# A change to a kernel

A Trainium2 kernel in Tile. Each change is traced through the code before it is run; then its result is given, and at the end why.

## The inputs

From the reference program:

~~~python
D_MODEL = 1024
BATCH = 1
SEQ = 2048
DEPTH = 1
MEM_LEN = 256
RMS_EPS = 1e-6
RW_HEADS = 8
RW_HEAD_DIM = 64
RW_WIDTH = RW_HEADS * RW_HEAD_DIM
DECAY_LORA = 64
AAA_LORA = 64
LNX_EPS = 64e-5
L2_EPS = 1e-12
SW_HEADS = 8
SW_KV_HEADS = 2
SW_GROUP = SW_HEADS // SW_KV_HEADS
SW_HEAD_DIM = 64
SW_WIDTH = SW_HEADS * SW_HEAD_DIM
SW_KV_WIDTH = SW_KV_HEADS * SW_HEAD_DIM
WINDOW = 128
BLOCK = 128
ROPE_THETA = 10000.0
NEG_INF = -1e30
X_HEADS = 4
X_HEAD_DIM = 128
X_WIDTH = X_HEADS * X_HEAD_DIM
N_BRANCHES = 3
IN_SPLITS = (RW_WIDTH, RW_WIDTH, RW_WIDTH, DECAY_LORA, AAA_LORA, RW_WIDTH,
             SW_WIDTH, SW_KV_WIDTH, SW_KV_WIDTH, SW_WIDTH,
             X_WIDTH, X_WIDTH,
             N_BRANCHES * D_MODEL)
IN_WIDTH = sum(IN_SPLITS)
kernel_name = 'hybrid_rwkv7_swa_sink_memxattn_gated'
~~~

The reference program's inputs, by name, type and shape:

~~~text
x: float32 [1, 2048, 1024]
mem: float32 [1, 256, 1024]
positions: int32 [1, 2048]
norm_g: float32 [1, 1024]
mem_norm_g: float32 [1, 1024]
w_in: float32 [1, 1024, 7552]
mu_rkv: float32 [1, 3, 512]
mu_wa: float32 [1, 2, 64]
w0: float32 [1, 512]
w2: float32 [1, 64, 512]
a0: float32 [1, 512]
a2: float32 [1, 64, 512]
k_k: float32 [1, 512]
k_a: float32 [1, 512]
r_k: float32 [1, 8, 64]
lnx_g: float32 [1, 512]
lnx_b: float32 [1, 512]
q_norm_g: float32 [1, 64]
k_norm_g: float32 [1, 64]
sinks: float32 [1, 8]
xq_norm_g: float32 [1, 128]
xk_norm_g: float32 [1, 128]
w_mem_kv: float32 [1, 1024, 1024]
w_proj_a: float32 [1, 512, 1024]
w_proj_b: float32 [1, 512, 1024]
w_proj_c: float32 [1, 512, 1024]
w_out: float32 [1, 1024, 1024]
~~~

## The kernel

This version passes the check below. Parts that the changes do not touch are left out, as marked.

~~~python
import math
from contextlib import ExitStack
import numpy as np
import concourse.bass as bass
import concourse.tile as tile
from concourse import mybir
F32 = mybir.dt.float32
F32R = mybir.dt.float32r
BF16 = mybir.dt.bfloat16
I32 = mybir.dt.int32
AF = mybir.ActivationFunctionType
ALU = mybir.AluOpType
AX = mybir.AxisListType
PSUM = bass.MemoryType.PSUM
T, D, M = 2048, 1024, 256
TB = 512
NG = 12
NRT = 6
C = 64
NC_ = TB // C
EPS = 1e-6
DEC = 0.5 * math.exp(-0.5)
B_R, B_K, B_V, B_WA, B_ZA, B_Q, B_SK, B_SV, B_ZB, B_XQ, B_ZC, B_G = 0, 4, 8, 12, 13, 17, 21, 22, 23, 27, 31, 35
PV = {}
_n = 0
for _name, _w in (("norm_g", 8), ("mem_norm_g", 8), ("mu_r", 4), ("mu_k", 4), ("mu_v", 4), ("mu_wa", 1),
                  ("w0", 4), ("a0", 4), ("k_k", 4), ("k_a", 4), ("r_k", 4), ("lnx_g", 4), ("lnx_b", 4),
                  ("q_g", 1), ("k_g", 1), ("xq_g", 1), ("xk_g", 1)):
    PV[_name] = (_n, _w)
    _n += _w
NPV = _n
LAT = {"PE": 200, "DVE": 45, "ACT": 35, "POOL": 80, "SP": 30}
NAMES = {mybir.EngineType.PE: "PE", mybir.EngineType.DVE: "DVE", mybir.EngineType.Activation: "ACT",
         mybir.EngineType.Pool: "POOL", mybir.EngineType.SP: "SP"}
class Step:
    def __init__(self, ins, masks):
        self.ins, self.eng = ins, NAMES[ins.engine]
        self.reads, self.writes = ([self.region(a.bass_ap, masks) for a in aps if getattr(a, "bass_ap", None) is not None]
                                   for aps in (ins.ins, ins.outs))
        self.reads, self.writes = ([r for r in l if r] for l in (self.reads, self.writes))
        self.before, self.after, self.opens, self.end = set(), [], [], None
        self.bytes = 512 * self.n((self.writes + self.reads)[0]) if self.is_dma() else 0
        getattr(self, "cost_" + ("SP" if self.bytes else self.eng))()
    def is_dma(self):
        return isinstance(self.ins, mybir.InstDMA)
    @staticmethod
    def region(ap, masks):
# ... lines 48 to 53 left out
        key = dims, ap.offset, row
        if key not in masks:
            p, f = divmod(ap.offset, row)
            m = 1 << f
            for st, n in reversed(dims[1:]):
                if st:
                    m = sum(m << st * i for i in range(n)) if st * n < 4096 else -1
            masks[key] = sum(1 << q for q in range(p // 32, (p + dims[0][1] - 1) // 32 + 1)), m
        return (t.name, *masks[key], dims, False, ap.dtype)
    def n(self, r):
        return math.prod(d[1] for d in r[3][1:])
    def cost_PE(self):
        out, mov, w = self.writes[0], *self.reads[:2]
        n = self.n(out)
        self.tile = tuple(128 if r[3][0][1] > 64 else 64 if r[3][0][1] > 32 else 32 for r in (mov, out))
        self.dense = mov[5] == F32R
        if self.dense:
            self.busy = 14 + 0.424 * n
        elif self.ins.is_transpose:
            self.busy = 108 if self.tile[0] == 128 else 55
        elif self.tile[1] == 128:
            self.busy = 223 + max(0, n - 128) * 1.7 if self.tile[0] == 128 else 175 + max(0, n - 128) * 0.9
        else:
            self.busy = max(58, 0.86 * n)
        self.dur = max(270, self.busy + 160)
    def cost_ACT(self):
        r = self.reads[0]
        self.dur = (170 if r[4] else 206) + 0.83 * self.n(r) + 90 * (len(self.reads) - 1 + len(self.writes) - 1)
        self.busy = self.dur - 85
    def cost_DVE(self):
        r, two = self.reads[0] if self.reads else self.writes[0], sum(self.n(x) > 1 for x in self.reads) > 1
        slow = two or r[4] or type(self.ins).__name__ not in ("InstTensorScalarPtr", "InstTensorCopy", "InstMemset")
        self.dur = 155 + (1.05 if slow else 0.53) * self.n(r) + 30 * (len(self.reads) - 1)
        self.busy = max(60, self.dur - 85)
    def cost_POOL(self):
        n = self.n(self.writes[0])
        two = len(self.reads) > 1
        self.dur = (1300 if n > 256 else 900 if n > 64 else 450 + 150 * n) if two else 180 + 0.8 * n
        self.busy = self.dur + 80
    def cost_SP(self):
        self.dur, self.busy = 2200, 420
def steps(instructions, manual, ahead=1000):
    out, masks, seen, byname, opener = [], {}, {}, {}, {}
    for ins in instructions:
        if isinstance(ins, mybir.BassTilePoolBoundary):
            continue
        s = Step(ins, masks)
        for rs, w in ((s.reads, False), (s.writes, True)):
            for name, parts, words, _, psum, _ in rs:
                s.before |= {q for q, w2, p2, m2 in seen.get(name, ()) if (w or w2 or psum) and q is not s and p2 & parts and m2 & words}
        for name, parts, words, *_ in s.reads:
            seen.setdefault(name, []).append((s, False, parts, words))
# ... lines 106 to 113 left out
        s.rank = len(out)
# ... lines 115 to 123 left out
    def __init__(self, bufs):
        self.free, self.queue = [None] * bufs, []
def lay_out(tc, todo):
# ... lines 127 to 144 left out
    def seen_by(s, b):
        if b.eng == s.eng:
            return 0 if s.eng == "PE" else b.end + 30
        return b.end + LAT[s.eng]
    def room(s):
        at = 0.0
        for name in s.opens:
            t = tags[source[name]]
            if t.queue[heads[source[name]]] != name or not t.free:
                return None
            old = t.free[0]
            if old:
                at = max([at] + [seen_by(s, b) for b in last[old].values()])
        return at
    def offer(s):
        at = room(s)
        if at is None:
            parked.add(s)
            ready[s.eng].pop(s, None)
        else:
            parked.discard(s)
            ready[s.eng][s] = max([at] + [seen_by(s, b) for b in s.before])
    last = {name: {} for name in users}
    for s in todo:
        if not missing[s]:
            offer(s)
    tile, fp32, wires = (128, 128), False, 0
    for _ in todo:
        best = None
        for e, rs in ready.items():
            if rs:
                at = max(clock[e], min(rs.values()))
                if best is None or at < best[0]:
                    best = at, e
        at, e = best
        can = [s for s, t in ready[e].items() if t <= at]
        s = min(can, key=lambda s: s.rank)
        if e == "PE":
            s = min(can, key=lambda s: (s.dense, fp32 and s.tile != tile, s.rank))
            if s.tile != tile:
                at += 95
            clock[e] = at + s.busy
            if s.dense and fp32:
                clock[e] += 95
            elif s.tile != tile and s.tile[1] < 128:
                clock[e] += 49
            tile, fp32 = s.tile, not s.dense
        else:
            clock[e] = at + s.busy
        s.end = at + s.dur
        if s.bytes:
            wires = s.end = max(wires, s.end) + s.bytes / 330
        del ready[e][s]
        orders[e].append(s)
        again = set()
        for name in s.opens:
# ... lines 201 to 219 left out
def order(tc, manual):
    orders = lay_out(tc, steps(list(tc.nc.cur_bb.bb.instructions), manual))
    how = mybir.DependencyInfo(mybir.DependencyClass.NoSync, mybir.DependencyReason.DATA)
    for l in orders.values():
        for a, b in zip(l, l[1:]):
            tc.add_manual_dep(b.ins, a.ins.name, how, reason="order")
def build(tc, A, nsb=4):
    nc = tc.nc
    es = ExitStack()
    V, S, G, PE = nc.vector, nc.scalar, nc.gpsimd, nc.tensor
    def pool(name, bufs, **kw):
        return es.enter_context(tc.tile_pool(name=name, bufs=bufs, **kw))
    fp = pool("fp", 1)
    hp = pool("hp", 1)
    wp = pool("wp", 8)
    rp = pool("rp", 1)
    yp = pool("yp", 4)
    mp = pool("mp", 9)
    gp_ = pool("gp", NG)
    bp = pool("bp", 1)
    cp = pool("cp", 1)
    xp = pool("xp", 1)
    def g2(dt=F32, shape=(128, TB)):
        return gp_.tile(list(shape), dt, name="g2")
    ps = pool("ps", 1, space=PSUM)
    def mm_ps():
        return ps.tile([128, 512], F32, name="mm", bufs=2)
    def rw_ps():
        return ps.tile([128, 512], F32, name="rw", bufs=2)
    def s_ps():
        return ps.tile([128, 512], F32, name="as_", bufs=2)
    def o_ps():
        return ps.tile([128, 512], F32, name="oo", bufs=1)
    manual = {}
    def behind(later, earlier, done=False):
        manual.setdefault(later.ins.name, []).append(earlier.ins.name)
        tc.add_manual_dep(later.ins, earlier.ins.name, mybir.DependencyInfo(
            mybir.DependencyClass.Sync if done else mybir.DependencyClass.NoSync, mybir.DependencyReason.DATA), reason="order")
    def const(name, shape, src=None):
        t = (bp if name == "ident" else fp if name == "eye32" else cp).tile(shape, F32, name="c_" + name)
        nc.sync.dma_start(t, A[name] if src is None else src)
        return t
# ... lines 262 to 266 left out
    ident = const("ident", [128, 128])
    pv = const("pv", [128, NPV])
    x0 = []
    for h in (0, 2):
        x0.append([])
        for i in (h, h + 1):
            x0[-1].append([])
            for u in range(2):
                xt = g2() if h else rp.tile([128, TB], F32, name="rt", bufs=NRT)
# ... lines 276 to 278 left out
    bones = const("bones", [128, 2])
    ropec = const("ropec", [128, 2])
    nsink = const("sinks", [128, 8])
    gmask = cp.tile([128, 128], BF16, name="gmask")
    amask = bp.tile([128, 256], BF16, name="amask")
    def pcol(name, i=0):
        o, w = PV[name]
        return pv[:, o + i:o + i + 1]
    def pcols(name):
        o, w = PV[name]
        return pv[:, o:o + w]
    dv = fp.tile([128, 64], F32, name="dv")
    DV = {}
    def derive(name, w):
        o = sum(x[1] for x in DV.values())
        DV[name] = (o, w)
        return dv[:, o:o + w]
    def dcol(name, i=0):
        return dv[:, DV[name][0] + i:DV[name][0] + i + 1]
    for nm in ("mu_r", "mu_k", "mu_v", "mu_wa"):
# ... lines 299 to 304 left out
    smask = bp.tile([128, TB], BF16, name="smask")
    G.memset(smask, 1.0)
    G.memset(smask.rearrange("p (c t) -> p c t", t=C)[:, :, 0], 0.0)
    mhalf = cp.tile([128, 32], F32, name="mhalf")
    G.memset(mhalf, -0.5)
    def rpow(out, in_, add, scale=1.0):
        if scale == 1.0:
            G.tensor_scalar(out, in_, add, None, op0=ALU.add)
        else:
            G.tensor_scalar(out, in_, scale, add, op0=ALU.mult, op1=ALU.add)
        n = out.shape[-1]
        G.tensor_tensor(out, out, mhalf[:, :n], op=ALU.pow)
    dp = pool("dp", 1, space=bass.MemoryType.DRAM)
    kept = {}
    def wblock(src, key=None):
        w = wp.tile([128, 2, 512], F32R, name="whl")
        if key in kept:
            nc.sync.dma_start(w.bitcast(F32), kept[key])
            return w[:, 0], w[:, 1]
        raw = wp.tile([128, 512], F32, name="whl")
        nc.sync.dma_start(raw, src)
        S.activation(w[:, 0], raw, AF.Copy)
        V.tensor_tensor(w[:, 1], raw, w[:, 0].bitcast(F32), op=ALU.subtract)
        if key is not None and nsb > 1:
            kept[key] = dp.tile([128, 2, 512], F32, name=f"k{len(kept)}")
            nc.sync.dma_start(kept[key], w.bitcast(F32))
        return w[:, 0], w[:, 1]
    def wtiles(src, k, key=None):
        for b in range(2):
            hi, lo = (t.rearrange("p (k c) -> p k c", k=k // 2) for t in wblock(src[:, b * 512:(b + 1) * 512], key and key + (b,)))
            for j in range(k // 2):
                yield hi[:, j], lo[:, j]
    def gemm3(out, pairs):
        n = len(pairs)
        for i, ((lh, ll), (rh, rl)) in enumerate(pairs):
            PE.matmul(out, lh, rh, start=i == 0, stop=False)
            PE.matmul(out, lh, rl, start=False, stop=False)
            PE.matmul(out, ll, rh, start=False, stop=i == n - 1)
    def norm_T(src_rows, ntile, g, hi, lo, ahead=None):
        ss = xp.tile([128, 4, 2], F32, name="ss", bufs=2)
        rs = xp.tile([128, 4], F32, name="rs", bufs=2)
        def load(h):
            xs = []
            for i in (h, h + 1):
                xs.append([tmp(), tmp()])
                for u in range(2):
                    nc.scalar.dma_start(xs[-1][u], src_rows(i)[:, u * 512:(u + 1) * 512])
            return xs
        for h in range(0, ntile, 2):
            xs = ahead[h // 2] if ahead else load(h)
            for i, xt in zip((h, h + 1), xs):
                for u in range(2):
                    sq = rp.tile([128, 512], BF16, name="ibc", bufs=2)
                    if ahead and u:
                        V.tensor_tensor_reduce(sq, xt[u], xt[u], 1.0, 0.0, ALU.mult, ALU.add, ss[:, i, u:u + 1])
                    else:
                        S.activation(sq, xt[u], AF.Square, accum_out=ss[:, i, u:u + 1])
            V.tensor_tensor(rs[:, h:h + 2], ss[:, h:h + 2, 0], ss[:, h:h + 2, 1], op=ALU.add)
            rpow(rs[:, h:h + 2], rs[:, h:h + 2], EPS, 1.0 / D)
            for i, xt in zip((h, h + 1), xs):
                for u in range(2):
                    V.tensor_scalar(xt[u], xt[u], rs[:, i:i + 1], None, op0=ALU.mult)
            for k in range(0, 8, 2):
                pt = (s_ps if ahead and k % 4 else rw_ps)().rearrange("p (k t) -> p k t", k=2)
                for kk in range(2):
                    for i, xt in enumerate(xs):
                        PE.transpose(pt[:, kk, i * 128:(i + 1) * 128], xt[k // 4][:, (k + kk) % 4 * 128:(k + kk) % 4 * 128 + 128], ident)
                for kk in range(2):
                    o = slice(h * 128, (h + 2) * 128)
                    a, b = (t[(k + kk) // 2][:, (k + kk) % 2, o] if isinstance(t, list) else t[:, k + kk, o] for t in (hi, lo))
                    S.activation(a, pt[:, kk, :256], AF.Copy, scale=g[:, k + kk:k + kk + 1])
                    V.scalar_tensor_tensor(b, pt[:, kk, :256], g[:, k + kk:k + kk + 1], a.bitcast(F32), op0=ALU.mult, op1=ALU.subtract)
    def proj(blk, hT, n=TB):
        o = mm_ps()
        gemm3(o[:, :n], [(w, (hT[0][:, k, :n], hT[1][:, k, :n])) for k, w in enumerate(wtiles(A["w_in"][blk], 8, ("in", blk)))])
        return o
    def tok_stat(sq, nh, ntile, out):
        rhs = bones if nh == 2 else ones1
        for i in range(ntile):
            PE.matmul(out[:, i * nh:(i + 1) * nh], sq[:, i * 128:(i + 1) * 128], rhs, start=True, stop=True)
    ones1 = cp.tile([128, 1], F32, name="ones1")
    V.memset(ones1, 1.0)
    def bcast_T(out, st, nh, ntile):
        w = 128 // nh
        rep = tmp()[:, :ntile * 128]
        V.tensor_copy(rep.rearrange("p (a b) -> p a b", b=w), st[:, :ntile * nh].unsqueeze(2).to_broadcast([128, ntile * nh, w]))
        for i in range(ntile):
            PE.transpose(out[:, i * 128:(i + 1) * 128], rep[:, i * 128:(i + 1) * 128], ident)
    cosT = bp.tile([128, TB], F32, name="cosT")
    sinT = bp.tile([128, TB], F32, name="sinT")
    def rope_tables(b):
        TWO_PI = 2 * math.pi
        parts, rest = [], TWO_PI
        for _ in range(3):
            m, e = math.frexp(rest)
            q = math.ldexp(math.floor(m * 512), e - 9)
            parts.append(q)
            rest -= q
        parts.append(float(np.float32(rest)))
# ... lines 404 to 427 left out
    HALVES = [(i + 16) % 32 for i in range(32)]
    def rope(out, u):
        sh = g2()
        V.stream_shuffle(sh, u, HALVES)
        V.tensor_tensor(u, u, cosT, op=ALU.mult)
        V.tensor_tensor(sh, sh, sinT, op=ALU.mult)
        V.tensor_tensor(out, u, sh, op=ALU.add)
    Kd = [dp.tile([128, 2, M], F32, name=f"mk{h}") for h in range(4)]
    Vd = dp.tile([128, 2, 512], F32, name="mv")
    def hT_tiles():
        return (hp.tile([128, 8, TB], F32R, name="hH"), hp.tile([128, 8, TB], F32R, name="hL"))
    def mem_norm():
        m4 = [[mp.tile([128, 2, M], F32R, name="mB") for _ in range(4)] for _ in range(2)]
        norm_T(None, 2, pcols("mem_norm_g"), *m4, ahead=[mem0])
        return [[t[k // 2][:, k % 2] for k in range(8)] for t in m4]
    def mem_kv(mT):
        kgs, sts = {}, {}
        def keys(h):
            o = mm_ps()[:, :M]
            gemm3(o, [(w, (mT[0][k], mT[1][k])) for k, w in enumerate(wtiles(A["w_mk"][h], 8))])
            sq = g2()[:, :M]
            S.activation(sq, o, AF.Square)
            kg = g2()[:, :M]
            S.activation(kg, o, AF.Copy, scale=dcol("xg"))
            kgs[h] = sq, kg
        def stats(h):
            st = s_ps()
            tok_stat(kgs[h][0], 1, 2, st)
            rs = xp.tile([128, 8], F32, name="st8", bufs=2)
            V.tensor_copy(rs[:, :2], st[:, :2])
            rpow(rs[:, :2], rs[:, :2], EPS, 1.0 / 128)
            sts[h] = rs
        def scaled(h):
            kg = kgs[h][1]
            bc = s_ps()
            bcast_T(bc, sts[h], 1, 2)
            V.tensor_tensor(kg, kg, bc[:, :M], op=ALU.mult)
            km = rp.tile([128, 2, M], F32R, name="km", bufs=2)
            S.activation(km[:, 0], kg, AF.Copy)
            V.tensor_tensor(km[:, 1], kg, km[:, 0].bitcast(F32), op=ALU.subtract)
            nc.sync.dma_start(Kd[h], km.bitcast(F32))
        o = [o_ps(), s_ps()]
        for h in range(6):
            if h < 4:
                keys(h)
                yield 3.921
            if 1 <= h < 5:
                stats(h - 1)
            if h >= 2:
                scaled(h - 2)
            yield 1.796
            if h < 4:
                continue
            for k in range(4 * h - 16, 4 * h - 12):
                wh, wl = wblock(A["w_mv"][k])
                for i in range(2):
                    sl = slice(i * 128, (i + 1) * 128)
                    PE.matmul(o[i], mT[0][k][:, sl], wh, start=k == 0, stop=False)
                    PE.matmul(o[i], mT[0][k][:, sl], wl, start=False, stop=False)
                    PE.matmul(o[i], mT[1][k][:, sl], wh, start=False, stop=k == 7)
        for i in range(2):
            t = g2()
            S.activation(t, o[i], AF.Copy)
            nc.sync.dma_start(Vd[:, i], t)
        yield 9.836
    carry = [cp.tile([128, 13], F32, name=f"carry{i}") for i in range(2)]
    G.memset(carry[0], 0.0)
    Sst = bp.tile([128, 4, 64], F32, name="Sst")
    G.memset(Sst, 0.0)
    Pt = cp.tile([128, NC_, 65], F32, name="Pt")
    G.memset(Pt, 1.0)
    def chunks(t):
        return t.rearrange("p (c t) -> p c t", t=C)
    def shift(o, blk, mu, omu, sb, tag, bufs=1):
        t = rp.tile([128, TB], F32, name=tag, bufs=bufs)
        S.activation(t, o, AF.Copy, scale=omu)
        V.scalar_tensor_tensor(t[:, 1:], o[:, :TB - 1], mu, t[:, 1:], op0=ALU.mult, op1=ALU.add)
        V.scalar_tensor_tensor(t[:, 0:1], carry[sb % 2][:, blk:blk + 1], mu, t[:, 0:1], op0=ALU.mult, op1=ALU.add)
        V.tensor_copy(carry[1 - sb % 2][:, blk:blk + 1], o[:, TB - 1:TB])
        return t
    def tmp(tag="rt", bufs=NRT):
        return rp.tile([128, TB], F32, name=tag, bufs=bufs)
    EV, OD = slice(0, 64), slice(64, 128)
    pend = []
    def rwkv_prep(p, i, Z, sb, hT, lwla, group):
        def big(name):
            if not i:
                return rp.tile([128, NC_, 128], F32, name=name)
            t = wp.tile([128, NC_, 128], F32, name="whl")
            G.memset(t[:, 0, 0:1], 0.0)
            return t
        QE, QO, AB, BK = (big(n) for n in ("QE", "QO", "AB", "BK"))
        bk = BK.rearrange("p c (s t) -> p c s t", t=C)
        bkT = BK.rearrange("p c f -> p (c f)").rearrange("p (e c t) -> p e c t", e=2, t=C)
        kp = proj(B_K + p, hT)
        k = shift(kp, B_K + p, pcol("mu_k", p), dcol("omu_k", p), sb, "rk_")
        w2a2 = xp.tile([128, 128], F32, name="rep", bufs=2)
        nc.sync.dma_start(w2a2, A["w2a2"][:, p * 128:(p + 1) * 128])
        pw = rw_ps()
        PE.matmul(pw, w2a2[EV], lwla[EV], start=True, stop=True)
        pa = rw_ps()
        PE.matmul(pa, w2a2[OD], lwla[OD], start=True, stop=True)
        th = tmp()
        S.activation(th, pw, AF.Tanh, scale=0.5, bias=dcol("hw0", p))
        ta = tmp()
        S.activation(ta, pa, AF.Tanh, scale=0.5, bias=dcol("ha0", p))
        V.tensor_scalar(th, th, 1.0, None, op0=ALU.add)
        cum = tmp()
        V.tensor_tensor_scan(cum, smask, th, 0.0, ALU.mult, ALU.add)
        S.activation(Pt[:, :, 1:], chunks(cum), AF.Exp, scale=-DEC)
        Pl = xp.tile([128, NC_], F32, name="Pl", bufs=4)
        S.activation(Pl, Pt[:, :, C], AF.Copy)
        iP = tmp()
        S.activation(iP, cum, AF.Exp, scale=DEC)
# ... lines 542 to 545 left out
        S.activation(sq, k, AF.Square, scale=pcol("k_k", p))
        st = rw_ps()
        tok_stat(sq, 2, 4, st)
        rs = xp.tile([128, 8], F32, name="st8", bufs=2)
# ... lines 550 to 555 left out
        t1 = tmp()
        V.tensor_tensor(chunks(t1), chunks(kkh), Pt[:, :, :C], op=ALU.mult)
        for Q, h in ((QE, EV), (QO, OD)):
            V.scalar_tensor_tensor(Q[h, :, :C], chunks(t1)[h], -2.0, chunks(rs2)[h], op0=ALU.mult, op1=ALU.mult)
        t2 = tmp()
        V.scalar_tensor_tensor(t2, ta, 1.0, kkh, op0=ALU.add, op1=ALU.mult)
        for s, h in ((0, EV), (1, OD)):
            V.tensor_tensor(bk[h, :, s], chunks(t2)[h], chunks(iP)[h], op=ALU.mult)
        f = tmp()
        S.activation(f, ta, AF.Identity, scale=dcol("hk_a", p), bias=dcol("ohk_a", p))
        V.tensor_tensor(k, k, f, op=ALU.mult)
        for s, h in ((1, EV), (0, OD)):
            V.tensor_tensor(bk[h, :, s], chunks(k)[h], chunks(iP)[h], op=ALU.mult)
        rpj = proj(B_R + p, hT)
        r = shift(rpj, B_R + p, pcol("mu_r", p), dcol("omu_r", p), sb, "rr_")
        for Q, h in ((QE, EV), (QO, OD)):
            V.tensor_tensor(Q[h, :, C:], chunks(r)[h], Pt[h, :, 1:], op=ALU.mult)
        V.tensor_tensor(r, r, k, op=ALU.mult)
        yield 12
        for c0 in range(0, NC_, 4):
            two = ((QE, EV, OD), (QO, OD, EV))
            gs = [rw_ps().rearrange("p (c t) -> p c t", c=4) for _ in two]
            for c in range(4):
                for (Q, h, oh), g in zip(two, gs):
                    PE.matmul(g[:, c], BK[h, c0 + c], Q[h, c0 + c], start=True, stop=True)
            for (Q, h, oh), g in zip(two, gs):
                V.tensor_tensor(AB[h, c0:c0 + 4], g[h], gmask[h].unsqueeze(1).to_broadcast([64, 4, 128]), op=ALU.mult)
                V.tensor_tensor(Q[oh, c0:c0 + 4], g[oh], gmask[oh].unsqueeze(1).to_broadcast([64, 4, 128]), op=ALU.mult)
        Nc = rp.tile([128, NC_, 32], F32, name="Nc")
        for q in range(4):
            qs = slice(32 * q, 32 * q + 32)
            S.activation(Nc[qs], AB[qs, :, 32 * (q % 2):32 * (q % 2) + 32], AF.Copy)
        yield 6.862
        Y = rp.tile([128, NC_, 32], F32, name="Yi")
        V.tensor_copy(Y, eye32.unsqueeze(1).to_broadcast([128, NC_, 32]))
        for s in range(31):
            n = 31 - s
            bc = rp.tile([128, NC_, 32], F32, name="ibc", bufs=2)
            V.stream_shuffle(bc[:, :, :n], Nc[:, :, s + 1:], [s] * 32)
            V.tensor_tensor(bc[:, :, :n], bc[:, :, :n], Y[:, :, s:s + 1].to_broadcast([128, NC_, n]), op=ALU.mult)
            V.tensor_tensor(Y[:, :, s + 1:], Y[:, :, s + 1:], bc[:, :, :n], op=ALU.add)
        yield 18.909
        X = rp.tile([128, NC_, 32], F32, name="ibc", bufs=2)
        V.transpose(X.rearrange("p a b -> p (a b)"), Y.rearrange("p a b -> p (a b)"))
        for q in range(4):
            qs = slice(32 * q, 32 * q + 32)
            S.activation(AB[qs, :, 32 * (q % 2):32 * (q % 2) + 32], Y[qs], AF.Copy)
        vp = proj(B_V + p, hT)
        v = shift(vp, B_V + p, pcol("mu_v", p), dcol("omu_v", p), sb, "rk_")
        pks = [chunks(rw_ps()) for _ in range(2)]
        for c in range(NC_):
            for pk, h in zip(pks, (EV, OD)):
                PE.transpose(pk[:, c], BK[h, c], ident[h, h])
        for e in range(2):
            S.activation(bkT[:, e], pks[e], AF.Copy)
        R = rp.tile([128, NC_, 32], F32, name="ibc", bufs=2)
        pr = rw_ps().rearrange("p (c t) -> p c t", t=32)
        po = pr[:, NC_:]
        halves = [(slice(b, b + 32), slice(b + 32, b + 64)) for b in (0, 64)]
        for c in range(NC_):
            for u, l in halves:
                PE.matmul(pr[l, c], AB[u, c, 32:64], X[u, c], start=True, stop=True)
        for u, l in halves:
            V.tensor_copy(R[l], pr[l, :NC_])
        pb = rw_ps()
        rkb = xp.tile([128, 2, 64], F32, name="rep", bufs=2)
        V.tensor_scalar(rkb, bones.unsqueeze(2).to_broadcast([128, 2, 64]), dcol("hr_k", p), None, op0=ALU.mult)
        PE.matmul(pb, rkb.rearrange("p a b -> p (a b)"), r, start=True, stop=True)
        yt = yp.tile([128, TB], F32, name="ya")
        V.tensor_tensor(yt, pb, v, op=ALU.mult)
        pv_ = rw_ps().rearrange("p (c e v) -> p c e v", c=NC_ // 2, e=2)
        for c in range(NC_ // 2):
            PE.transpose(pv_[:, c].rearrange("p e v -> p (e v)"), v[:, 2 * c * C:2 * (c + 1) * C], ident)
        Zc = Z[:, i].rearrange("p e (c o) v -> p e c o v", o=2)
        for o, h in enumerate((EV, OD)):
            S.activation(Zc[OD, 0, :, o], pv_[h, :, 0], AF.Copy)
            S.activation(Zc[EV, 1, :, o], pv_[h, :, 1], AF.Copy)
        for c in range(NC_):
            for u, l in halves:
                PE.matmul(po[u, c], R[l, c], Y[l, c], start=True, stop=True)
        for u, l in halves:
            S.activation(AB[u, :, 32:64], po[u, :NC_], AF.Copy)
        yield 2.967
        for e, h in ((0, EV), (1, OD)):
            S.activation(Z[h, i, e, 0], Sst[h, p], AF.Copy)
        group.append((p, (QE, QO), AB, bkT, Pl, yt))
    def rwkv_chain(group, Z, hT, yas):
        n = len(group)
        per = NC_ // n
        HH = [(i, e, h, g) for i, g in enumerate(group) for e, h in ((0, EV), (1, OD))]
        ycs = []
        def burst(ms, prev=None, after=()):
            for m in ms:
                for u in after:
                    behind(m, u, True)
                if prev:
                    behind(m, prev)
                after, prev = (), m
            return prev
        def yslot(i, c, e):
            return yps[OD if (c + e) % 2 else EV, i, c % per // 2, e]
        def from_u(c):
            return [PE.matmul(yslot(i, c, e), g[2][h, c, C:], Z[h, i, e, c], start=False, stop=i == n - 1 and c % per == per - 1) for i, e, h, g in HH]
        upds = []
        for c in range(NC_):
            if c % per == 0:
                yps = ps.tile([128, n, per // 2, 2, C], F32, name="yps", bufs=1)
            pw = rw_ps()[:, :n * C].rearrange("p (i t) -> p i t", i=n)
            prev = burst([PE.matmul(pw[h, i], g[1][e][:, c, :C], Z[:, i, e, c], start=True, stop=True) for i, e, h, g in HH], None, upds)
            burst([PE.matmul(yslot(i, c, e), g[1][e][:, c, C:], Z[:, i, e, c], start=i == 0 and c % per == 0, stop=False) for i, e, h, g in HH], prev)
            W = rp.tile([128, n, C], F32, name="W", bufs=1)
            V.tensor_copy(W, pw)
            SP = rp.tile([128, n, C], F32, name="SP", bufs=1)
            for i, e, h, g in HH:
                S.activation(SP[h, i], Z[h, i, e, c], AF.Copy, scale=g[4][h, c:c + 1])
            pu = rw_ps()[:, :n * C].rearrange("p (i t) -> p i t", i=n)
            prev = burst([PE.matmul(pu[h, i], g[2][h, c, :C], W[h, i], start=True, stop=True) for i, e, h, g in HH])
            if c % per:
                prev = burst(from_u(c - 1), prev)
            V.tensor_copy(Z[EV, :n, 0, c], pu[EV])
            upd = V.tensor_copy(Z[OD, :n, 1, c], pu[OD])
            pS = rw_ps()[:, :n * C].rearrange("p (i t) -> p i t", i=n)
            prev = burst([PE.matmul(pS[h, i], g[3][:, e, c], Z[:, i, e, c], start=True, stop=True) for i, e, h, g in HH], prev, [upd])
            upds = [V.scalar_tensor_tensor(Sst[h, g[0]] if c == NC_ - 1 else Z[h, i, e, c + 1], pS[h, i], g[4][h, c:c + 1], SP[h, i], op0=ALU.mult, op1=ALU.add)
                    for i, e, h, g in HH]
            yield 4.247
            if c % per == per - 1:
                burst(from_u(c), prev, upds[:1])
                mean = xp.tile([128, 8], F32, name="st8", bufs=2)
                V.tensor_reduce(mean, yps.rearrange("p i t e v -> p (i t e) v"), axis=AX.X, op=ALU.add)
                V.tensor_scalar(mean, mean, 1.0 / C, None, op0=ALU.mult)
                for i in range(n):
                    if c < per:
                        ycs.append(tmp())
                    V.tensor_tensor(chunks(ycs[i])[:, c // per * per:(c // per + 1) * per], yps[:, i].rearrange("p t e v -> p (t e) v"),
                                    mean[:, i * per:(i + 1) * per].unsqueeze(2).to_broadcast([128, per, C]), op=ALU.subtract)
        for (p, _, _, _, _, yt), yc in zip(group, ycs):
            ysq = tmp()
            S.activation(ysq, yc, AF.Square)
            var = xp.tile([128, 8], F32, name="var", bufs=2)
            V.tensor_reduce(var, chunks(ysq), axis=AX.X, op=ALU.add)
            rpow(var, var, 64e-5, 1.0 / C)
            z = silu2(B_ZA + p, hT)
            def rest(p=p, yt=yt, yc=yc, var=var, z=z):
                V.tensor_tensor(chunks(yc), chunks(yc), var.unsqueeze(2).to_broadcast([128, NC_, C]), op=ALU.mult)
                pt = rw_ps()
# ... lines 702 to 713 left out
    def silu2(blk, hT):
        o = proj(blk, hT)
        t = g2()
        S.activation(t, o, AF.Tanh, scale=0.5)
        V.scalar_tensor_tensor(t, t, 1.0, o, op0=ALU.add, op1=ALU.mult)
        return t
    def split_y(y, yh, yl, br, j, sb):
        a = yp.tile([128, TB], F32R, name="yh")
        b = yp.tile([128, TB], F32R, name="yl")
        S.activation(a, y, AF.Copy)
        V.tensor_tensor(b, y, a.bitcast(F32), op=ALU.subtract)
        yh.append(a)
        yl.append(b)
    def cross_head(h, sb, hT, yh, yl):
        km = rp.tile([128, 2, M], F32R, name="km", bufs=2)
        nc.sync.dma_start(km.bitcast(F32), Kd[h])
        vm = rp.tile([128, 2, 128], F32, name="vm", bufs=2)
# ... lines 731 to 734 left out
        V.tensor_tensor(ql, o, qh.bitcast(F32), op=ALU.subtract)
# ... lines 736 to 740 left out
        rs = xp.tile([128, 8], F32, name="st8", bufs=2)
        V.tensor_copy(rs[:, :4], st[:, :4])
        rpow(rs[:, :4], rs[:, :4], 128 * EPS)
        mx = xp.tile([128, 8], F32, name="mx", bufs=2)
# ... lines 745 to 761 left out
        dn = xp.tile([128, 8], F32, name="dn", bufs=2)
# ... lines 763 to 779 left out
        V.tensor_tensor(z, oo, z, op=ALU.mult)
        split_y(z, yh, yl, "c", h, sb)
        yield 6.427
    kH = bp.tile([128, 2, 128 + TB], F32R, name="KsH")
    kL = bp.tile([128, 2, 128 + TB], F32R, name="KsL")
    vt = bp.tile([128, 5, 128], F32, name="Vt")
    def swa_kv(sb, hT):
# ... lines 787 to 795 left out
        S.activation(kg, kp, AF.Copy, scale=pcol("k_g"))
        st = s_ps()
        tok_stat(sq, 2, 4, st)
        rs = xp.tile([128, 8], F32, name="st8", bufs=2)
# ... lines 800 to 804 left out
        V.tensor_tensor(kg, kg, bc, op=ALU.mult)
# ... lines 806 to 818 left out
    def swa_pair(j, sb, hT, yh, yl):
# ... lines 820 to 824 left out
        S.activation(qg, qp, AF.Copy, scale=pcol("q_g"))
# ... lines 826 to 833 left out
        rs = xp.tile([128, 8], F32, name="st8", bufs=2)
# ... lines 835 to 837 left out
        mx = xp.tile([128, 4, 4], F32, name="mxs", bufs=2)
# ... lines 839 to 857 left out
        dn = xp.tile([128, 4, 2], F32, name="dns", bufs=2)
# ... lines 859 to 866 left out
        V.tensor_scalar(dn, dn, 2.0, None, op0=ALU.mult)
# ... lines 868 to 870 left out
        for b in range(4):
# ... lines 872 to 879 left out
            P_ = g2(shape=(128, 2, 2, 128))
# ... lines 881 to 886 left out
        V.tensor_tensor(z, ops_, z, op=ALU.mult)
        split_y(z, yh, yl, "b", j, sb)
        yield 6
    def gate(i, o, hT):
        gp = proj(B_G + 8 * i + o, hT)
        t = g2()
        S.activation(t, gp, AF.Tanh, scale=0.5)
        return t
    def merge(i, yh, yl, accs, hT, first=False, orange=range(8), gates=None):
        for o in orange:
# ... lines 897 to 901 left out
            if first:
                acc = mp.tile([128, TB], F32, name="mB")
                V.scalar_tensor_tensor(acc, g, 1.0, pp, op0=ALU.add, op1=ALU.mult)
                accs.append(acc)
            else:
                V.scalar_tensor_tensor(g, g, 1.0, pp, op0=ALU.add, op1=ALU.mult)
                V.tensor_tensor(accs[o], accs[o], g, op=ALU.add)
    def output(sb, accs):
        mh, ml = [], []
        for o in range(8):
            a = g2(F32R)
            S.activation(a, accs[o], AF.Copy)
            b = mp.tile([128, TB], F32R, name="mB")
            V.tensor_tensor(b, accs[o], a.bitcast(F32), op=ALU.subtract)
            mh.append(a)
            ml.append(b)
        for n in range(2):
            op = [mm_ps(), s_ps(), mm_ps(), s_ps()]
            for k in range(8):
                wh, wl = wblock(A["w_out"][n, k], ("out", n, k))
                for tt in range(4):
                    tk = slice(tt * 128, (tt + 1) * 128)
                    PE.matmul(op[tt], mh[k][:, tk], wh, start=k == 0, stop=False)
                    PE.matmul(op[tt], mh[k][:, tk], wl, start=False, stop=False)
                    PE.matmul(op[tt], ml[k][:, tk], wh, start=False, stop=k == 7)
            for tt in range(4):
                rows = slice(sb * TB + tt * 128, sb * TB + (tt + 1) * 128)
                xr = g2()
                nc.scalar.dma_start(xr, A["x"][rows, n * 512:(n + 1) * 512])
                V.scalar_tensor_tensor(xr, op[tt], 0.5, xr, op0=ALU.mult, op1=ALU.add)
                nc.scalar.dma_start(A["out"][rows, n * 512:(n + 1) * 512], xr)
    def masks():
        for t, n in ((gmask, "gmask"), (amask, "amask")):
            full = g2()[:, :t.shape[1]]
            nc.sync.dma_start(full, A[n])
            G.tensor_copy(t, full)
    def x_norm(sb):
        t = hT_tiles()
        norm_T(lambda i: A["x"][sb * TB + i * 128:sb * TB + (i + 1) * 128, :], 4, pcols("norm_g"), *t, ahead=None if sb else x0)
        return t
    mT = mem_norm()
    hT = x_norm(0)
    masks()
    for _ in mem_kv(mT):
        pass
    for sb in range(nsb):
        wa = proj(B_WA, hT)
        lwla = shift(wa, B_WA, pcol("mu_wa"), dcol("omu_wa"), sb, "lwla")
        S.activation(lwla[EV], lwla[EV], AF.Tanh)
        yas = []
        ya, yb, yc_ = ([], []), ([], []), ([], [])
        accs = []
        def stream_r():
            n = 2 if sb else 1
            for p0 in range(0, 4, n):
                group, Z = [], rp.tile([128, 2, 2, NC_, C], F32, name="Z")
                for p in range(p0, p0 + n):
                    yield from rwkv_prep(p, p - p0, Z, sb, hT, lwla, group)
                yield from rwkv_chain(group, Z, hT, yas)
            while pend:
                pend.pop(0)()
            yield 0.412
        def stream_f():
            for h in range(4):
                yield from cross_head(h, sb, hT, *yc_)
            rope_tables(sb)
            yield from swa_kv(sb, hT)
            yield 6.938
            for j in range(4):
                yield from weave(swa_pair(j, sb, hT, *yb), merge(2, *yc_, accs, hT, first=True, orange=(2 * j, 2 * j + 1)))
            yield from merge(1, *yb, accs, hT)
            for o in range(8):
                gates.append(gate(0, o, hT))
                yield 5.908
        gates = []
        def slower(g, f):
            for d in g:
                yield f * d
        for _ in weave(stream_r(), slower(stream_f(), 1.531)):
# ... lines 981 to 983 left out
        for _ in merge(0, *ya, accs, hT, gates=gates):
# ... lines 985 to 994 left out
        live.sort(key=lambda x: x[:2])
# ... lines 996 to 1006 left out
def perm64():
    return np.concatenate([np.r_[0:16], np.r_[32:48], np.r_[16:32], np.r_[48:64]])
def host(inputs):
    f = np.float32
    g = {k: np.asarray(v)[0] if k not in ("x", "mem", "positions") else np.asarray(v) for k, v in inputs.items()}
    pm = perm64()
    w = g["w_in"]
    cols = np.arange(w.shape[1])
    for base, n in ((2176, 8), (2688, 2)):
        cols[base:base + 64 * n] = (base + 64 * np.arange(n)[:, None] + pm[None, :]).ravel()
    w = w[:, cols]
    A = {}
    A["w_in"] = w.reshape(8, 128, 59, 128).transpose(2, 1, 0, 3).reshape(59, 128, 1024)
    A["w_proj"] = np.stack([g["w_proj_" + b].reshape(4, 128, 8, 128).transpose(2, 1, 0, 3).reshape(8, 128, 512) for b in "abc"])
    A["w_out"] = g["w_out"].reshape(8, 128, 2, 512).transpose(2, 0, 1, 3)
    A["w_mk"] = g["w_mem_kv"][:, :512].reshape(8, 128, 4, 128).transpose(2, 1, 0, 3).reshape(4, 128, 1024)
    A["w_mv"] = g["w_mem_kv"][:, 512:].reshape(8, 128, 512)
    A["x"] = g["x"][0]
    A["mem"] = g["mem"][0]
    A["positions"] = g["positions"]
    pvs = {"norm_g": g["norm_g"], "mem_norm_g": g["mem_norm_g"], "mu_r": g["mu_rkv"][0], "mu_k": g["mu_rkv"][1],
           "mu_v": g["mu_rkv"][2], "mu_wa": g["mu_wa"].reshape(-1), "w0": g["w0"], "a0": g["a0"], "k_k": g["k_k"],
           "k_a": g["k_a"], "r_k": g["r_k"].reshape(-1), "lnx_g": g["lnx_g"], "lnx_b": g["lnx_b"],
           "q_g": np.tile(g["q_norm_g"][pm], 2), "k_g": np.tile(g["k_norm_g"][pm], 2),
           "xq_g": g["xq_norm_g"], "xk_g": g["xk_norm_g"]}
    A["pv"] = np.concatenate([pvs[n].reshape(PV[n][1], 128).T for n in PV], axis=1)
    A["sinks"] = np.broadcast_to(g["sinks"][None, :], (128, 8))
    A["w2a2"] = np.concatenate([g["w2"], g["a2"]], axis=0)
    A["ident"] = np.eye(128, dtype=f)
    pI, cI = np.arange(128)[:, None], np.arange(128)[None, :]
    A["gmask"] = np.where(cI < 64, pI % 64 < cI, pI % 64 <= cI - 64).astype(f)
    kj = np.arange(256)[None, :]
    A["amask"] = np.where((kj > pI) & (kj <= pI + 128), 0.0, -1e30).astype(f)
    A["bones"] = (pI // 64 == np.arange(2)[None, :]).astype(f)
    A["eye32"] = (pI % 32 == np.arange(32)[None, :]).astype(f)
    ch = pm[np.arange(128) % 64]
    inv = INV[ch % 32]
    A["ropec"] = np.stack([inv, np.where(ch < 32, -1.0, 1.0).astype(f)], axis=1)
    return {k: np.ascontiguousarray(v) for k, v in A.items()}
INV = (10000.0 ** (-np.arange(32) / 32)).astype(np.float32)
def kernel(**inputs):
    import concourse.bacc as bacc
    from concourse.bass_utils import run_bass_kernel_spmd
    nc = bacc.Bacc("TRN2", target_bir_lowering=False, num_devices=1)
    arrays, A = {}, {}
    for n, a in host(inputs).items():
        arrays["in_" + n] = a
        A[n] = nc.dram_tensor("in_" + n, a.shape, mybir.dt.from_np(a.dtype), kind="ExternalInput").ap()
    A["out"] = nc.dram_tensor("out_0", (T, D), F32, kind="ExternalOutput").ap()
    with tile.TileContext(nc) as tc:
        build(tc, A)
    r = run_bass_kernel_spmd(nc, [arrays], core_ids=[0])
    return r.results[0]["out_0"].reshape(1, T, D)
~~~

## The check

Each version is built for the chip and then run in the instruction-level simulator with its race detector on. The run must end, and the outputs must be finite and agree with the reference within bounds. A version can fail by a data race, a semaphore race, a deadlock, NaN or inf, wrong values, a read of memory that it has not written, or a refusal by the build. The simulator fills memory that was never written with NaN and refuses most reads of bytes that still belong to an earlier tile. Tile gives a tile its slot at its first write; tiles of one tag take their slots in the order in which the code first writes them, while other ready work may be reordered; a deadlock over slots is found when the kernel is built. The race detector takes semaphore waits and drains, with what follows from them, as order. Queue order serves between TensorE's matmuls and transposes, except in the row-tile case below; on another engine it does not order a compute instruction's write after an earlier compute instruction's read, whatever the distance. It also counts as data races, when nothing orders them, two engines on one PSUM bank and 32-partition quadrant, reads included; two matmuls from different row tiles of one tiling mode into one bank and quadrant; and two Pool instructions in which different Q7 cores both read or both write the same 16 partitions, the cores being counted from each operand's start partition. A wait on an engine's compute instruction covers its earlier compute instructions. Most reads of SBUF or PSUM bytes last written under another tensor's name are refused, padding included.

## Change 1, to the kernel above

~~~diff
--- before.py
+++ after.py
@@ -16,6 +16,7 @@
 TB = 512
 NG = 12
 NRT = 6
+RING = 10
 C = 64
 NC_ = TB // C
 EPS = 1e-6
@@ -78,12 +79,16 @@
         self.dur = max(270, self.busy + 160)
     def cost_ACT(self):
         r = self.reads[0]
-        self.dur = (170 if r[4] else 206) + 0.83 * self.n(r) + 90 * (len(self.reads) - 1 + len(self.writes) - 1)
+        self.dur = (170 if r[4] else 206) + 0.83 * self.n(r) + 90 * max(0, len(self.reads) - 1)
+        if self.ins.func == AF.Sin:
+            self.dur += 1300
         self.busy = self.dur - 85
     def cost_DVE(self):
         r, two = self.reads[0] if self.reads else self.writes[0], sum(self.n(x) > 1 for x in self.reads) > 1
         slow = two or r[4] or type(self.ins).__name__ not in ("InstTensorScalarPtr", "InstTensorCopy", "InstMemset")
         self.dur = 155 + (1.05 if slow else 0.53) * self.n(r) + 30 * (len(self.reads) - 1)
+        if getattr(self.ins, "is_tensor_tensor_scan", False):
+            self.dur = 150 + 2.1 * self.n(r)
         self.busy = max(60, self.dur - 85)
     def cost_POOL(self):
         n = self.n(self.writes[0])
@@ -180,7 +185,7 @@
         can = [s for s, t in ready[e].items() if t <= at]
         s = min(can, key=lambda s: s.rank)
         if e == "PE":
-            s = min(can, key=lambda s: (s.dense, fp32 and s.tile != tile, s.rank))
+            s = min(can, key=lambda s: (fp32 and s.tile != tile, s.rank))
             if s.tile != tile:
                 at += 95
             clock[e] = at + s.busy
@@ -231,7 +236,7 @@
         return es.enter_context(tc.tile_pool(name=name, bufs=bufs, **kw))
     fp = pool("fp", 1)
     hp = pool("hp", 1)
-    wp = pool("wp", 8)
+    wp = pool("wp", RING)
     rp = pool("rp", 1)
     yp = pool("yp", 4)
     mp = pool("mp", 9)
@@ -382,6 +387,8 @@
         rhs = bones if nh == 2 else ones1
         for i in range(ntile):
             PE.matmul(out[:, i * nh:(i + 1) * nh], sq[:, i * 128:(i + 1) * 128], rhs, start=True, stop=True)
+    bones2 = cp.tile([128, 128], F32R, name="bones2")
+    V.tensor_copy(bones2.rearrange("p (a b) -> p a b", b=64), bones.unsqueeze(2).to_broadcast([128, 2, 64]))
     ones1 = cp.tile([128, 1], F32, name="ones1")
     V.memset(ones1, 1.0)
     def bcast_T(out, st, nh, ntile):
@@ -440,6 +447,24 @@
         m4 = [[mp.tile([128, 2, M], F32R, name="mB") for _ in range(4)] for _ in range(2)]
         norm_T(None, 2, pcols("mem_norm_g"), *m4, ahead=[mem0])
         return [[t[k // 2][:, k % 2] for k in range(8)] for t in m4]
+    LRd = dp.tile([128, 4, 512], F32, name="lr")
+    def low_rank():
+        for i, h, l in ((0, EV, OD), (1, OD, EV)):
+            raw, hi, lo = g2(), g2(F32R), g2(F32R)
+            nc.sync.dma_start(raw, A["w2a2"][i])
+            S.activation(hi, raw, AF.Copy)
+            G.memset(lo[l].bitcast(F32), 0.0)
+            V.tensor_tensor(lo[h], raw[h], hi[h].bitcast(F32), op=ALU.subtract)
+            for u, t in ((0, hi), (1, lo)):
+                nc.sync.dma_start(LRd[:, 2 * i + u], t.bitcast(F32))
+    def low_split(t):
+        out = []
+        for h, l in ((EV, OD), (OD, EV)):
+            x = rp.tile([128, TB], F32R, name="lr%d" % len(out))
+            S.activation(x[h], t[h], AF.Copy)
+            V.tensor_tensor(x[l], t[h], x[h].bitcast(F32), op=ALU.subtract)
+            out.append(x)
+        return out
     def mem_kv(mT):
         kgs, sts = {}, {}
         def keys(h):
@@ -518,15 +543,14 @@
             return t
         QE, QO, AB, BK = (big(n) for n in ("QE", "QO", "AB", "BK"))
         bk = BK.rearrange("p c (s t) -> p c s t", t=C)
-        bkT = BK.rearrange("p c f -> p (c f)").rearrange("p (e c t) -> p e c t", e=2, t=C)
         kp = proj(B_K + p, hT)
         k = shift(kp, B_K + p, pcol("mu_k", p), dcol("omu_k", p), sb, "rk_")
-        w2a2 = xp.tile([128, 128], F32, name="rep", bufs=2)
-        nc.sync.dma_start(w2a2, A["w2a2"][:, p * 128:(p + 1) * 128])
-        pw = rw_ps()
-        PE.matmul(pw, w2a2[EV], lwla[EV], start=True, stop=True)
-        pa = rw_ps()
-        PE.matmul(pa, w2a2[OD], lwla[OD], start=True, stop=True)
+        w4 = xp.tile([128, 4, 128], F32R, name="w4", bufs=2)
+        nc.sync.dma_start(w4.bitcast(F32), LRd[:, :, p * 128:(p + 1) * 128])
+        pw, pa = rw_ps(), rw_ps()
+        for i, o in enumerate((pw, pa)):
+            for u in range(2):
+                PE.matmul(o, w4[:, 2 * i + u], lwla[i], start=u == 0, stop=u == 1)
         th = tmp()
         S.activation(th, pw, AF.Tanh, scale=0.5, bias=dcol("hw0", p))
         ta = tmp()
@@ -570,8 +594,16 @@
         r = shift(rpj, B_R + p, pcol("mu_r", p), dcol("omu_r", p), sb, "rr_")
         for Q, h in ((QE, EV), (QO, OD)):
             V.tensor_tensor(Q[h, :, C:], chunks(r)[h], Pt[h, :, 1:], op=ALU.mult)
-        V.tensor_tensor(r, r, k, op=ALU.mult)
+        V.scalar_tensor_tensor(r, r, dcol("hr_k", p), k, op0=ALU.mult, op1=ALU.mult)
+        rkh, rkl = (rp.tile([128, TB], F32R, name="rt", bufs=NRT) for _ in range(2))
+        S.activation(rkh, r, AF.Copy)
+        V.tensor_tensor(rkl, r, rkh.bitcast(F32), op=ALU.subtract)
         yield 12
+        pb = rw_ps()
+        PE.matmul(pb, bones2, rkh, start=True, stop=False)
+        PE.matmul(pb, bones2, rkl, start=False, stop=True)
+        yt = yp.tile([128, TB], F32, name="ya")
+        S.activation(yt, pb, AF.Copy)
         for c0 in range(0, NC_, 4):
             two = ((QE, EV, OD), (QO, OD, EV))
             gs = [rw_ps().rearrange("p (c t) -> p c t", c=4) for _ in two]
@@ -602,12 +634,11 @@
             S.activation(AB[qs, :, 32 * (q % 2):32 * (q % 2) + 32], Y[qs], AF.Copy)
         vp = proj(B_V + p, hT)
         v = shift(vp, B_V + p, pcol("mu_v", p), dcol("omu_v", p), sb, "rk_")
-        pks = [chunks(rw_ps()) for _ in range(2)]
+        pks = [rw_ps().rearrange("p (c t) -> p c t", c=4) for _ in range(2)]
         for c in range(NC_):
-            for pk, h in zip(pks, (EV, OD)):
-                PE.transpose(pk[:, c], BK[h, c], ident[h, h])
-        for e in range(2):
-            S.activation(bkT[:, e], pks[e], AF.Copy)
+            PE.transpose(pks[c // 4][:, c % 4], BK[:, c], ident)
+        for k in range(2):
+            S.activation(BK[:, 4 * k:4 * k + 4], pks[k], AF.Copy)
         R = rp.tile([128, NC_, 32], F32, name="ibc", bufs=2)
         pr = rw_ps().rearrange("p (c t) -> p c t", t=32)
         po = pr[:, NC_:]
@@ -617,12 +648,7 @@
                 PE.matmul(pr[l, c], AB[u, c, 32:64], X[u, c], start=True, stop=True)
         for u, l in halves:
             V.tensor_copy(R[l], pr[l, :NC_])
-        pb = rw_ps()
-        rkb = xp.tile([128, 2, 64], F32, name="rep", bufs=2)
-        V.tensor_scalar(rkb, bones.unsqueeze(2).to_broadcast([128, 2, 64]), dcol("hr_k", p), None, op0=ALU.mult)
-        PE.matmul(pb, rkb.rearrange("p a b -> p (a b)"), r, start=True, stop=True)
-        yt = yp.tile([128, TB], F32, name="ya")
-        V.tensor_tensor(yt, pb, v, op=ALU.mult)
+        V.tensor_tensor(yt, yt, v, op=ALU.mult)
         pv_ = rw_ps().rearrange("p (c e v) -> p c e v", c=NC_ // 2, e=2)
         for c in range(NC_ // 2):
             PE.transpose(pv_[:, c].rearrange("p e v -> p (e v)"), v[:, 2 * c * C:2 * (c + 1) * C], ident)
@@ -638,7 +664,7 @@
         yield 2.967
         for e, h in ((0, EV), (1, OD)):
             S.activation(Z[h, i, e, 0], Sst[h, p], AF.Copy)
-        group.append((p, (QE, QO), AB, bkT, Pl, yt))
+        group.append((p, (QE, QO), AB, BK, Pl, yt))
     def rwkv_chain(group, Z, hT, yas):
         n = len(group)
         per = NC_ // n
@@ -675,7 +701,7 @@
             V.tensor_copy(Z[EV, :n, 0, c], pu[EV])
             upd = V.tensor_copy(Z[OD, :n, 1, c], pu[OD])
             pS = rw_ps()[:, :n * C].rearrange("p (i t) -> p i t", i=n)
-            prev = burst([PE.matmul(pS[h, i], g[3][:, e, c], Z[:, i, e, c], start=True, stop=True) for i, e, h, g in HH], prev, [upd])
+            prev = burst([PE.matmul(pS[h, i], g[3][:, c, h], Z[:, i, e, c], start=True, stop=True) for i, e, h, g in HH], prev, [upd])
             upds = [V.scalar_tensor_tensor(Sst[h, g[0]] if c == NC_ - 1 else Z[h, i, e, c + 1], pS[h, i], g[4][h, c:c + 1], SP[h, i], op0=ALU.mult, op1=ALU.add)
                     for i, e, h, g in HH]
             yield 4.247
@@ -917,14 +943,20 @@
             ml.append(b)
         for n in range(2):
             op = [mm_ps(), s_ps(), mm_ps(), s_ps()]
-            for k in range(8):
-                wh, wl = wblock(A["w_out"][n, k], ("out", n, k))
+            last = n == 1 and sb == nsb - 1
+            ws = [wblock(A["w_out"][n, k], ("out", n, k)) for k in range(8)] if last else None
+            def add(k, tt, wh, wl):
+                tk = slice(tt * 128, (tt + 1) * 128)
+                PE.matmul(op[tt], mh[k][:, tk], wh, start=k == 0, stop=False)
+                PE.matmul(op[tt], mh[k][:, tk], wl, start=False, stop=False)
+                PE.matmul(op[tt], ml[k][:, tk], wh, start=False, stop=k == 7)
+            for k in range(0 if last else 8):
+                w = wblock(A["w_out"][n, k], ("out", n, k))
                 for tt in range(4):
-                    tk = slice(tt * 128, (tt + 1) * 128)
-                    PE.matmul(op[tt], mh[k][:, tk], wh, start=k == 0, stop=False)
-                    PE.matmul(op[tt], mh[k][:, tk], wl, start=False, stop=False)
-                    PE.matmul(op[tt], ml[k][:, tk], wh, start=False, stop=k == 7)
+                    add(k, tt, *w)
             for tt in range(4):
+                for k in range(8 if last else 0):
+                    add(k, tt, *ws[k])
                 rows = slice(sb * TB + tt * 128, sb * TB + (tt + 1) * 128)
                 xr = g2()
                 nc.scalar.dma_start(xr, A["x"][rows, n * 512:(n + 1) * 512])
@@ -941,18 +973,20 @@
         return t
     mT = mem_norm()
     hT = x_norm(0)
+    low_rank()
     masks()
     for _ in mem_kv(mT):
         pass
     for sb in range(nsb):
         wa = proj(B_WA, hT)
-        lwla = shift(wa, B_WA, pcol("mu_wa"), dcol("omu_wa"), sb, "lwla")
+        lwla = shift(wa, B_WA, pcol("mu_wa"), dcol("omu_wa"), sb, "rt", NRT)
         S.activation(lwla[EV], lwla[EV], AF.Tanh)
+        lwla = low_split(lwla)
         yas = []
         ya, yb, yc_ = ([], []), ([], []), ([], [])
         accs = []
         def stream_r():
-            n = 2 if sb else 1
+            n = 2
             for p0 in range(0, 4, n):
                 group, Z = [], rp.tile([128, 2, 2, NC_, C], F32, name="Z")
                 for p in range(p0, p0 + n):
@@ -1031,7 +1065,7 @@
            "xq_g": g["xq_norm_g"], "xk_g": g["xk_norm_g"]}
     A["pv"] = np.concatenate([pvs[n].reshape(PV[n][1], 128).T for n in PV], axis=1)
     A["sinks"] = np.broadcast_to(g["sinks"][None, :], (128, 8))
-    A["w2a2"] = np.concatenate([g["w2"], g["a2"]], axis=0)
+    A["w2a2"] = np.stack([np.concatenate([g[n], g[n]], axis=0) for n in ("w2", "a2")])
     A["ident"] = np.eye(128, dtype=f)
     pI, cI = np.arange(128)[:, None], np.arange(128)[None, :]
     A["gmask"] = np.where(cI < 64, pI % 64 < cI, pI % 64 <= cI - 64).astype(f)
@@ -1047,7 +1081,7 @@
 def kernel(**inputs):
     import concourse.bacc as bacc
     from concourse.bass_utils import run_bass_kernel_spmd
-    nc = bacc.Bacc("TRN2", target_bir_lowering=False, num_devices=1)
+    nc = bacc.Bacc("TRN2", target_bir_lowering=False, num_devices=1, dynamic_dma_scratch_size=1024)
     arrays, A = {}, {}
     for n, a in host(inputs).items():
         arrays["in_" + n] = a
~~~

### Trace

1. The hunks, in order.
- `RING = 10`: `wp` (tag "whl") goes from 8 to 10 slots.
- `cost_ACT`, `cost_DVE` and the PE pick key: cost model only; they change the order that `order` chains.
- `bones2`: new [128,128] F32R tile in `cp`.
- `LRd`, `low_rank`, `low_split`: DRAM [128,4,512], three `g2` per trip, new tags "lr0", "lr1".
- `rwkv_prep`: `bkT` removed; `w4` [128,4,128] F32R, bufs 2; new loop `for i, o in enumerate((pw, pa))`.
- `rkh`, `rkl` on tag "rt"; `pb` and `yt` move earlier.
- `BK` is transposed as whole 128x128 blocks through two "rw" banks; the chain reads `g[3][:, c, h]`.
- `output`: the last half holds 8 weight blocks at once.
- Main: `low_rank()` called, `lwla` on "rt" and then split, `n = 2` for every `sb`.
- Host: `w2a2` becomes [2,128,512]. `dynamic_dma_scratch_size=1024`.

2. SBUF per partition. Growth: two "whl" slots of 4096 = 8192; "lr0" and "lr1" 4096; `w4` 2 x 2048 = 4096; `bones2` 512. Tag "lwla" (2048) goes. "rep" (1024) loses both printed users. Net about +13.8 KiB to +14.8 KiB. The Trainium skill (SBUF — State Buffer) states that the DMA descriptor scratch takes 16 KiB per partition; the new argument appears to cut it to 1024 bytes, giving back 15360. The growth 16896 − 2048 = 14848 fits inside that even if "rep" stays. The full total cannot be formed; the margin is about 512 bytes or better.

3. `low_rank`. Trip i=0, h=EV: `raw` = [w2; w2], `hi` written on all 128 partitions, `lo[OD]` = 0 by memset, `lo[EV]` = raw − hi. Both go to `LRd[:, 0]` and `LRd[:, 1]`. Trip i=1: `lo[OD]` = residual of a2, `lo[EV]` = 0, into `LRd[:, 2:4]`. Every byte read by the DMAs is written first. The memset goes through an F32 view of an F32R tile, and the data reaches the matmul only through DRAM and `w4.bitcast(F32)`, so neither DMA casts. The subtract has both inputs on the same h.

4. `low_split`. For x0: `x[EV]` = hi(t[EV]), `x[OD]` = t[EV] − x[EV]. Both inputs start at partition 0 and the output at 64. The Trainium skill (VectorE: DVE Perf Modes) says the back end refuses differing start partitions among the SBUF inputs; the inputs agree here, and the output is not part of that comparison. For x1 both inputs start at 64. Does the product come out right? With u=0, `hi` = [wh; wh] against [xh; xl] gives wh·xh + wh·xl. With u=1, i=0, [wl; 0] gives wl·xh. For i=1, x1 holds hi on OD, and `lo` is nonzero on OD: al·xh. Both sums are three-term products, `start=u == 0` opens each bank, so the values hold.

5. The loop variable. `rwkv_prep(p, i, Z, ...)` takes `i = p - p0` as a parameter. The new line `for i, o in enumerate((pw, pa)):` is a plain for statement in the same function, so it rebinds `i`, and `i` is 1 afterwards on every call. Who reads `i` later?
- `big(name)` runs before the loop, so `if not i` still sees the true value.
- `Zc = Z[:, i].rearrange(...)` and the writes `Zc[OD, 0, :, o]`, `Zc[EV, 1, :, o]` come after.
- `S.activation(Z[h, i, e, 0], Sst[h, p], AF.Copy)` comes after.

Lines 542 to 545 and 550 to 555 of `rwkv_prep` are left out; no printed line restores `i`. By hand, sb=0, p0=0: p=0 should fill `Z[:, 0]` and fills `Z[:, 1]`; p=1 fills `Z[:, 1]` again, over it. `Z[:, 0]` receives no write in either prep.

6. The chain with n=2. `HH` enumerates the group afresh, so it holds i=0 and i=1. At c=0 the first instruction is `PE.matmul(pw[h, i], g[1][e][:, c, :C], Z[:, i, e, c], ...)` with i=0, e=0: it reads `Z[:, 0, 0, 0]` on 128 partitions. The EV half should hold the state copied from `Sst`, the OD half the transposed v. The only printed writes to `Z[.., 0, ..]` are `V.tensor_copy(Z[EV, :n, 0, c], pu[EV])` and the `upds`, which follow this matmul and depend on it through `W` and `pu`. So the read meets bytes of tag "Z" that nothing has written. On the first group the slot is new; for p0=2 a fresh `Z` tile takes the same single slot and the bytes belong to the earlier tile, which the check refuses outright. This is certain on every schedule.

7. Slots of "whl". With i=1 (true value, step 5) `big` holds four slots, now also at sb=0, where each uncached `wblock` needs `raw` and `w`: 4 + 2 = 6 of 10. In the last `output` half, the keys ("out", 1, k) were kept at sb=0, so each block takes one slot: 8 of 10, all released after tt=3. Room remains.

8. Slots of "rt" (6). `lwla` is released once `low_split` has read it. `rkh` and `rkl` are written just before `yield 12` and read straight after it. Of the earlier temporaries th, ta, cum, iP, t1, t2, f, each has its last printed reader before `rkh`, so those slots come free without waiting on `pb`. What `weave` places at the yield is left out.

9. `pb`. `bones2[p, a*64+b]` = bones[p, a], values 0 and 1, written whole by the copy. `r` carries `hr_k` per partition, the factor that `rkb` carried before, so the sum is unchanged. `yt` is written by the ACT copy and multiplied by `v` later. The bank is read before the two `gs` need both "rw" slots; the second `gs` waits on that copy, which waits on nothing later.

10. The `BK` transpose. Before: `bkT[:, e, c]` = BK[h, c] transposed, [128, 64]. Now `BK[:, c]` is the full transpose, whose columns h are the old partitions h, so `g[3][:, c, h]` is the same matrix. The copy for k=0 overwrites chunks 0 to 3 only, after their transposes. `for k in range(2)` rebinds `k`, but the tile `k` is last read in the `scalar_tensor_tensor` above it, so this shadowing does no harm.

11. `output`, last half. Each `op[tt]` is its own bank with `start=k == 0` and `stop=k == 7`; the order by tt changes no group.

12. Weighing. The build risks are the narrow SBUF margin, the float32r operands and the order from `lay_out`, all possible and none shown. The rebinding of `i` is certain: `Z[:, 0]` is read by the first chain matmul with no write before it. It may surface as NaN if the never-written first slot is filled rather than refused, but the first event is the read of unwritten memory. The version is expected to fail there.

Verdict before the run: it reads memory that it has not written, or goes out of bounds (chance of passing: 3 in 100).

### Result

The version read memory that it had not written, or went out of bounds.

~~~text
RuntimeError: Attempt to read data for sbuf tensor Z_732 (id: 135) accessed memory that's uninitialized
~~~

## Trying a fix

Step 5 of the trace found it: `for i, o in enumerate((pw, pa)):` leaves the parameter `i` of `rwkv_prep` at 1, so `Z[:, 0]` is never filled, and the chain's first matmul reads it. The message's `Z_732` is that tile of tag "Z". Renaming the loop variable restores `i`.

~~~diff
--- before.py
+++ after.py
@@ -549,7 +549,7 @@
         nc.sync.dma_start(w4.bitcast(F32), LRd[:, :, p * 128:(p + 1) * 128])
         pw, pa = rw_ps(), rw_ps()
-        for i, o in enumerate((pw, pa)):
+        for a, o in enumerate((pw, pa)):
             for u in range(2):
-                PE.matmul(o, w4[:, 2 * i + u], lwla[i], start=u == 0, stop=u == 1)
+                PE.matmul(o, w4[:, 2 * a + u], lwla[a], start=u == 0, stop=u == 1)
         th = tmp()
         S.activation(th, pw, AF.Tanh, scale=0.5, bias=dcol("hw0", p))
~~~

With `a` as the loop variable, `i` keeps `p - p0`, so p=0 fills `Z[:, 0]` and p=1 fills `Z[:, 1]` before the chain reads either. The build already got through slots and space, and the patch adds no tile. What remains is a second fault that the early stop hid: a race in the moved `pb` or the in-place `BK` copies, or a value error in the split products. None of these is visible in the printed lines. Chance of passing: 80 in 100.

The patched version passed the check.

The run confirms that giving `i` back its value clears the refusal and that no second fault trips the check; the patched version was not run on a chip. The patch cures the fault and gives up no part of the change.

## Why change 1 failed

The rule comes from Python, in which the kernel is built: the target of a `for` statement, unlike that of a comprehension, rebinds a name of the enclosing function, parameters included. Before the change no printed line of `rwkv_prep` rebound `i`, so the unchanged `Z` lines wrote the index that `rwkv_chain` later reads.

The code settles that a chip is harmed too (not run): the chain would multiply leftover SBUF bytes for i=0, and the state and v of p=0 would be overwritten by those of p=1.

The trace in hindsight. Step 5 decided it by finding the rebinding; step 6 followed it to the read.

Two details are false. Step 2 gives the net growth as 13.8 to 14.8 KiB, while 13824 to 14848 bytes are 13.5 to 14.5 KiB. Step 6 leaves `upd = V.tensor_copy(Z[OD, :n, 1, c], pu[OD])` out of the "only printed writes" at i=0; that write goes to e=1 and also follows the first matmul, so the conclusion stands.

Step 2 rested on a guess about `dynamic_dma_scratch_size=1024`. Step 5 rested on left-out lines of `rwkv_prep` not restoring `i`, step 8 on left-out lines and `weave`.

The first run reached the simulator, so the build accepted the SBUF total, the float32r operands and the slot order. The wording "uninitialized" points to the first group's `Z`, and the read was refused rather than passed on as NaN. The patched version keeps `for k in range(2)` and passes, which agrees with step 10.

To carry over. When a change adds a `for` loop inside a builder function, compare its target names with the function's parameters and locals, and list every later use of a name it rebinds, above all uses as a tile index.
